# A change to a kernel

A Trainium2 kernel in Tile. Each change is traced through the code before it is run; then its result is given, and at the end why.

## The inputs

From the reference program:

~~~python
D_MODEL = 2048
BATCH = 1
SEQ = 256
DEPTH = 2
DEC_BATCH = 8
DEC_SEQ = 4
PAST_LEN = 1024
PAGE_SIZE = 128
N_A_LAYERS = DEPTH // 2
N_B_LAYERS = DEPTH - N_A_LAYERS
HGRN_EXPAND = 128
HGRN_HEADS = D_MODEL // HGRN_EXPAND
HGRN_DK = HGRN_EXPAND
HGRN_DV = D_MODEL // HGRN_HEADS
HGRN_WIDTH = HGRN_HEADS * HGRN_DK
HGRN_CHUNK = 16
ATTN_HEAD_DIM = 64
ATTN_Q_HEADS = D_MODEL // ATTN_HEAD_DIM
ATTN_KV_HEADS = max(1, ATTN_Q_HEADS // 8)
ATTN_GROUP = ATTN_Q_HEADS // ATTN_KV_HEADS
WINDOW = 128
ROT_DIM = ATTN_HEAD_DIM // 4
ROPE_THETA = 500000.0
D_FF = int(math.ceil(8 * D_MODEL / 3 / 256)) * 256
RMS_EPS = 1e-6
kernel_name = "yoco_hgrn2_swa_sink_decode_step"
_drawn_inputs = setup_inputs
def setup_inputs(seed: int = 0) -> dict:
    key = jax.random.key(seed)
    ks = jax.random.split(key, 24)
    f32 = jnp.float32
    def w(k, shape, fan_in):
        return jax.random.normal(k, shape, f32) * (fan_in ** -0.5)
    def gain(k, shape):
        return 1.0 + 0.02 * jax.random.normal(k, shape, f32)
    w_buf = min(WINDOW, PAST_LEN)
    return {
        "x_prompt": jax.random.normal(ks[0], (BATCH, SEQ, D_MODEL), f32),
        "x_sample": jax.random.normal(ks[1], (DEC_BATCH, DEC_SEQ, D_MODEL), f32),
        "state_hgrn": jax.random.normal(ks[2], (N_A_LAYERS, DEC_BATCH, HGRN_HEADS, HGRN_DK, HGRN_DV), f32),
        "cache_k_win": jax.random.normal(ks[3], (DEC_BATCH, w_buf, ATTN_KV_HEADS, ATTN_HEAD_DIM), f32),
        "cache_v_win": jax.random.normal(ks[4], (DEC_BATCH, w_buf, ATTN_KV_HEADS, ATTN_HEAD_DIM), f32),
        "norm_mix_pre": gain(ks[5], (DEPTH, D_MODEL)),
        "norm_mix_post": gain(ks[6], (DEPTH, D_MODEL)),
        "norm_ffn_pre": gain(ks[7], (DEPTH, D_MODEL)),
        "norm_ffn_post": gain(ks[8], (DEPTH, D_MODEL)),
        "hgrn_w_in": w(ks[9], (N_A_LAYERS, D_MODEL, 4 * HGRN_WIDTH), D_MODEL),
        "hgrn_lower_bounds": jax.random.normal(ks[10], (N_A_LAYERS + 1, HGRN_WIDTH), f32),
        "hgrn_g_norm": gain(ks[11], (N_A_LAYERS, HGRN_HEADS * HGRN_DV)),
        "hgrn_w_out": w(ks[12], (N_A_LAYERS, HGRN_WIDTH, D_MODEL), HGRN_WIDTH),
        "kv_norm": gain(ks[13], (D_MODEL,)),
        "w_kv": w(ks[14], (D_MODEL, 2 * ATTN_KV_HEADS * ATTN_HEAD_DIM), D_MODEL),
        "attn_w_q": w(ks[15], (N_B_LAYERS, D_MODEL, ATTN_Q_HEADS * ATTN_HEAD_DIM), D_MODEL),
        "attn_sinks": 0.5 * jax.random.normal(ks[16], (N_B_LAYERS, ATTN_Q_HEADS), f32),
        "attn_w_out": w(ks[17], (N_B_LAYERS, ATTN_Q_HEADS * ATTN_HEAD_DIM, D_MODEL), ATTN_Q_HEADS * ATTN_HEAD_DIM),
        "ffn_w_gate_up": w(ks[18], (DEPTH, D_MODEL, 2 * D_FF), D_MODEL),
        "ffn_w_down": w(ks[19], (DEPTH, D_FF, D_MODEL), D_FF),
    }
def setup_inputs(seed=0):
    import zlib
    import numpy as np
    out = dict(_drawn_inputs(seed))
    spreads = {}
    factors = {'norm_ffn_post': 3.258,
     'hgrn_g_norm': 2.737,
     'kv_norm': 20.877,
     'attn_sinks': 14.122,
     'cache_k_win': 8.0,
     'cache_v_win': 8.0}
    for name, (base, spread) in spreads.items():
        noise = np.random.default_rng([zlib.crc32(name.encode()), seed]).standard_normal(out[name].shape)
        drawn = base * np.exp(spread * noise) if base else spread * noise
        out[name] = __import__('jax').numpy.asarray(drawn.astype(out[name].dtype))
    for name, factor in factors.items():
        out[name] = (out[name] * factor).astype(out[name].dtype)
    return out
~~~

## The kernel

This version passes the check below. Parts that the changes do not touch are left out, as marked.

~~~python
from collections import deque
from contextlib import ExitStack
import numpy as np
import concourse.bass as bass
import concourse.bacc as bacc
import concourse.tile as tile
from concourse import mybir
from concourse.bass_utils import run_bass_kernel_spmd
F32 = mybir.dt.float32
F32R = mybir.dt.float32r
BF16 = mybir.dt.bfloat16
U8 = mybir.dt.uint8
AF = mybir.ActivationFunctionType
ALU = mybir.AluOpType
P = 128
D = 2048
KT = D // P
TP = 256
NB = 8
TS = 32
NT = TP + TS
H = 16
DFF = 5632
NF = DFF // P
HD = 64
NPAIR = 2
WIN = 128
PAST = 1024
EPS = 1e-6
NEG = -1.0e30
ROT = 16
THETA = 500000.0
LEVELS = (1, 2, 4, 8, 16, 32, 64)
ORDER = np.concatenate([np.arange(P), np.arange(TP - 1, P - 1, -1)])
NL = len(LEVELS)
LOW = 5
KQ = 4 * P + 2 * TS
NMASK = LOW * TS + (NL - LOW) * P + P + 2 * TS
FFN_PARTS = (16, 16, 12)
PROJ_BANKS = 5
LEAD = 4
LOOK = 4
ND1, W1, ND2, W2 = 12, 2, 24, 3
XDELAY = 16
REC_DELAY = 2
SPACE = 3
WORK = 10
SQ = 2
CUT_A, CUT_B = 8, 8
PACE = 1
STEADY = 3
TL = 4
LAG = 1
RDEL, RPER, HDEL = 0, 2, 2
H2, H3, SLOAD = 13, 9, 5
W0 = 0
QB, OB = 1, 2
VB0, VBN = 4, 2
NDV, TURN = 2, 2
DEC0, DECN = 5, 4
L0, PD0, PP0 = 2, 1, 2
VIA_PE = (1, 2, 4, 5)
PTB, YA, YB = 1, 2, 2
SPLIT, SPLIT0 = 2, 2
GD, GP = 3, 2
BL = 2
WARM = 22
WARM0 = 8
EARLY = 2
TAIL = 2
MANUAL = {mybir.EngineType.PE, mybir.EngineType.Activation}
G_MIX_PRE, G_MIX_POST, G_FFN_PRE, G_FFN_POST = 0, 32, 64, 96
G_KV, G_GN, G_LB = 128, 144, 160
NG = 192
def weight_plan(I):
    plan = []
    for hd in range(H):
        plan += [I["w_in"][hd, c] for c in range(KT // 2)]
    def out(name, cuts):
        for k0, n in cuts:
            for mg in range(4):
                plan.extend(I[name][mg, k0 // 2 + c] for c in range(n // 2))
    def ffn(l):
        base = 0
        for n in FFN_PARTS:
            for g in range(n // 2):
                plan.extend(I["w_gu"][l, base // 2 + g, c] for c in range(KT // 2))
            for mg in range(4):
                plan.extend(I["w_dn"][l, mg, base // 2 + c] for c in range(n // 2))
            base += n
    def queries(qg):
        plan.extend(I["w_q"][qg, c] for c in range(KT // 2))
    out("w_oh", ((0, CUT_A), (CUT_A, KT - CUT_A)))
    ffn(0)
    queries(0)
    queries(1)
    plan.extend(I["w_kv"][c] for c in range(KT // 2))
    queries(2)
    queries(3)
    out("w_oa", ((0, CUT_B), (CUT_B, KT - CUT_B)))
    ffn(1)
    return plan
def trunk(tc, I, O):
    nc = tc.nc
    ctx = ExitStack()
    const = ctx.enter_context(tc.tile_pool(name="const", bufs=1))
    xa = ctx.enter_context(tc.tile_pool(name="xa", bufs=4))
    wr = ctx.enter_context(tc.tile_pool(name="wr", bufs=3))
    wh = ctx.enter_context(tc.tile_pool(name="wh", bufs=LEAD + 1))
    wl = ctx.enter_context(tc.tile_pool(name="wl", bufs=LEAD + 1))
    sc = ctx.enter_context(tc.tile_pool(name="sc", bufs=2))
    pp = ctx.enter_context(tc.tile_pool(name="pp", bufs=PROJ_BANKS, space=bass.MemoryType.PSUM))
    pm = ctx.enter_context(tc.tile_pool(name="pm", bufs=8 - PROJ_BANKS, space=bass.MemoryType.PSUM))
    ctx.enter_context(tc.manual_schedule(engines=MANUAL))
    def mm(out, lhsT, rhs, start, stop):
        nc.tensor.matmul(out, lhsT, rhs, start=start, stop=stop, skip_group_check=True)
    def strided(t, start, dims):
        return bass.AP(t.tensor, t.offset + start, [t.ap[0], *dims])
    def small():
        return pm.tile([P, 512], F32, tag="pm", name="pm")
    def warm(n, rhs):
        ps = small()
        for _ in range(n):
            mm(ps[:, :rhs.shape[-1]], rhs[:, :P], rhs, True, True)
    def work(name):
        return sc.tile([P, NT], F32, tag="w", name=name, bufs=WORK)
    both = const.tile([P, NG + KT * NT], F32, name="both")
    gains, h = both[:, :NG], both[:, NG:].rearrange("p (k n) -> p k n", k=KT)
    def load_x(queue, k0, k1):
        a, b = NG * (k0 > 0) + NT * k0, NG + NT * k1
        queue.dma_start(both[:, a:b], I["x"][:, a:b])
    load_x(nc.scalar, 0, 1)
    load_x(nc.scalar, 1, 2)
    early = sc.tile([P, P], BF16, tag="nms", name="early", bufs=1)
    nc.vector.memset(early, 1.0)
    ident = const.tile([P, P], F32, name="ident")
    ones = const.tile([P, P], F32, name="ones")
    nc.vector.memset(ones, 1.0)
    epsb = const.tile([P, 1], F32, name="epsb")
    nc.vector.memset(epsb, EPS)
    tasks = []
    clock = [0]
    def launch(gen, delay=0, period=1, late=False):
        task = [clock[0] + 1 + delay, period, gen, late]
        tasks.append(task)
        return task
    def step(task):
        try:
            next(task[2])
            task[0] = clock[0] + task[1]
        except StopIteration:
            tasks.remove(task)
    def tick():
        clock[0] += 1
        for task in sorted(tasks, key=lambda t: t[3]):
            if task in tasks and task[0] <= clock[0]:
                step(task)
    def finish(task):
        while task in tasks:
            step(task)
    def drain():
        while tasks:
            tick()
    plan = weight_plan(I)
    ready = deque()
    lows = deque()
    count = [0, 0]
    borrowed = []
    def split_next():
        n = count[0]
        raw = borrowed[n] if n < EARLY else wr.tile([P, 2, 512], F32, tag="raw", name="raw")
        hi = wh.tile([P, 2, 512], F32R, tag="hi", name="hi")
        lo = wl.tile([P, 2, 512], F32R, tag="lo", name="lo")
        flat = [z.rearrange("p a b -> p (a b)") for z in (raw, hi, lo)]
        cuts = ((0, 256, 512, 1024), (0, 512, 1024))[n] if n < EARLY else (0, 1024)
        pieces = [[z[:, c0:c1] for z in flat] for c0, c1 in zip(cuts, cuts[1:])]
        for (c0, c1), (r, _, _) in zip(zip(cuts, cuts[1:]), pieces):
            nc.sync.dma_start(r, plan[n][:, c0:c1])
        for r, u, l in pieces:
            nc.scalar.copy(u, r)
            lows.append(lambda r=r, u=u, l=l: nc.vector.tensor_sub(l, r, u.bitcast(F32)))
        ready.append((hi, lo))
        count[0] += 1
    def next_weights(lead):
        lead = min(lead, 1 + count[1] // 2)
        while count[0] < min(len(plan), count[1] + 1 + lead):
            while lows and len(lows) > LAG - 1:
                lows.popleft()()
            split_next()
        while lows and len(ready) - len(lows) < 1 + (lead > LAG):
            lows.popleft()()
        count[1] += 1
        return ready.popleft()
    def project(nk, xs, done, prep=None, each=None, lead=STEADY, look=LOOK):
        accs = [pp.tile([P, 512], F32, tag="acc", name="acc")[:, :NT] for _ in range(4)]
        ahead = 0
        tail = TAIL if each is not None else 0
        def passes(kt, ms, hi, lo):
            xh, xl = xs(kt)
            ws = [[w[:, kt % 2, m * P:(m + 1) * P] for w in (hi, lo)] for m in ms]
            for m, (w1, w2) in zip(ms, ws):
                mm(accs[m], w1, xh, kt == 0, False)
                if count[1] > EARLY:
                    mm(accs[m], w2, xh, False, False)
            for m, (w1, w2) in zip(ms, ws):
                mm(accs[m], w1, xl, False, kt == nk - 1)
            if count[1] <= EARLY:
                for m, (w1, w2) in zip(ms, ws):
                    mm(accs[m], w2, xh, False, False)
        for c in range(nk // 2 - tail):
            while prep is not None and ahead < min(nk, 2 * c + look):
                prep(ahead)
                ahead += 1
            w = next_weights(lead)
            for kt in (2 * c, 2 * c + 1):
                if prep is not None:
                    passes(kt, range(4), *w)
                else:
                    for m in range(4):
                        passes(kt, [m], *w)
                if kt == nk - 1:
                    done(accs)
                tick()
        if tail:
            kts = range(nk - 2 * tail, nk)
            ws = [next_weights(TL - n) for n in range(tail)]
            for m in range(4):
                for kt in kts:
                    passes(kt, [m], *ws[(kt - kts[0]) // 2])
                each(m, accs[m])
                for _ in range(tail // 2):
                    tick()
    def unload(accs):
        out = []
        for a in accs:
            t = work("un")
            nc.scalar.copy(t, a)
            out.append(t)
        return out
    def operand():
        return xa.tile([P, 8, 2, NT], F32R, tag="xa", name="xa")
    def mix_tile():
        return operand().bitcast(F32).rearrange("p a b n -> p (a b) n")
    def picker(tiles, base=0):
        return lambda kt: (tiles[(base + kt) // 8][:, (base + kt) % 8, 0, :], tiles[(base + kt) // 8][:, (base + kt) % 8, 1, :])
    def make_x(tiles, kt, gcol):
        xh, xl = picker(tiles)(kt)
        g = gains[:, gcol + kt:gcol + kt + 1]
        for c in parts(1 if kt else SPLIT0):
            nc.scalar.activation(xh[:, c], h[:, kt, c], AF.Identity, scale=g)
        def low():
            nc.vector.scalar_tensor_tensor(xl, h[:, kt, :], g, xh.bitcast(F32), op0=ALU.mult, op1=ALU.subtract)
        return low
    def root_tables(name="abs_reciprocal_sqrt_and_small"):
        nc.scalar.preload_act_table_set(name)
    def rsqrt_mean(out, y0, ms, totals, n):
        cuts = parts(len(totals))
        for c, total in zip(cuts, totals):
            nc.scalar.activation(y0[:, c], total, AF.Abs_reciprocal_sqrt, bias=epsb, scale=1.0 / n)
        for c, total in zip(cuts, totals):
            nc.vector.scalar_tensor_tensor(ms[:, c], total, n * EPS, y0[:, c], op0=ALU.add, op1=ALU.mult)
        for c in cuts:
            nc.vector.scalar_tensor_tensor(ms[:, c], ms[:, c], -0.5 / n, y0[:, c], op0=ALU.mult, op1=ALU.mult)
        for c in cuts:
            nc.vector.scalar_tensor_tensor(out[:, c], ms[:, c], 1.5, y0[:, c], op0=ALU.add, op1=ALU.mult)
    def parts(n):
        return [slice(NT // n * z, NT // n * (z + 1)) for z in range(n)]
    class Norm:
        def __init__(self, name):
            self.r = sc.tile([P, NT], F32, tag=name, name=name, bufs=1)
            self.ss = sc.tile([P, 2, NT], F32, tag="ss", name="ss", bufs=1)
            self.n = 0
            self.ps = None
            self.kept = None
        def square(self, src):
            if self.n == 0:
                nc.scalar.activation(self.ss, src, AF.Square)
                self.n = 1
                return lambda: None
            sq = sc.tile([P, 2, NT], F32, tag="sq", name="sq", bufs=SQ)
            nc.scalar.activation(sq, src, AF.Square)
            return lambda: nc.vector.tensor_add(self.ss, self.ss, sq)
        def square_one(self, src):
            sq = sc.tile([P, 2, NT], F32, tag="sq", name="sq", bufs=SQ)
            nc.scalar.activation(sq[:, 0, :], src, AF.Square)
            return lambda: nc.vector.tensor_add(self.ss[:, 0, :], self.ss[:, 0, :], sq[:, 0, :])
        def keep(self, src):
            self.kept = sc.tile([P, 2, NT], F32, tag="sq", name="sq", bufs=SQ)
            nc.scalar.activation(self.kept[:, 0, :], src, AF.Square)
        def fold(self):
            nc.vector.tensor_add(self.ss[:, 0, :], self.ss[:, 0, :], self.ss[:, 1, :])
        def flush(self, n=1):
            self.ps = [small()[:, :NT // n] for _ in range(n)]
            for c, ps in zip(parts(n), self.ps):
                mm(ps, ones, self.ss[:, 0, c], True, False)
            for c, ps in zip(parts(n), self.ps):
                if self.kept is not None:
                    mm(ps, ones, self.kept[:, 0, c], False, False)
        def tail(self, src):
            sq = sc.tile([P, 2, NT], F32, tag="sq", name="sq", bufs=SQ)
            for c, ps in zip(parts(len(self.ps)), self.ps):
                nc.scalar.activation(sq[:, 0, c], src[:, c], AF.Square)
                mm(ps, ones, sq[:, 0, c], False, True)
        def finish(self):
            ms = sc.tile([P, NT], F32, tag="nms", name="nms", bufs=1)
            y0 = sc.tile([P, NT], F32, tag="ny0", name="ny0", bufs=1)
            rsqrt_mean(self.r, y0, ms, self.ps, D)
    def pre_norm(wait, delay=0, pace=None):
        norm = Norm("rpre")
        pending = []
        def run():
            add = None
            for kt in range(0, KT, 2):
                nxt = norm.square(h[:, kt:kt + 2, :])
                if add is not None:
                    add()
                add = nxt
                for _ in range(pace or PACE):
                    yield
            add()
            norm.fold()
            for _ in range(wait):
                yield
            norm.flush()
            norm.finish()
            for f in pending:
                f()
        return norm.r, launch(run(), delay=delay), pending
    def gain(mix, gcol, kt):
        nc.scalar.activation(mix[:, kt, :], mix[:, kt, :], AF.Identity, scale=gains[:, gcol + kt:gcol + kt + 1])
    def post_norm(mix, norm, gcol, then):
        norm.finish()
        for kt in range(13, KT):
            gain(mix, gcol, kt)
        xlows = deque()
        def prep(kt):
            if kt == 0:
                for k in range(2):
                    for c in parts(SPLIT0):
                        nc.vector.tensor_mul(mix[:, k, c], mix[:, k, c], norm.r[:, c])
                    for c in parts(SPLIT0):
                        nc.vector.tensor_add(h[:, k, c], h[:, k, c], mix[:, k, c])
            elif kt % 2 == 0:
                two, hh = mix[:, kt:kt + 2, :], h[:, kt:kt + 2, :]
                nc.vector.tensor_mul(two, two, norm.r.unsqueeze(1).broadcast_to([P, 2, NT]))
                xlows.popleft()()
                nc.vector.tensor_add(hh, hh, two)
                if xlows:
                    xlows.popleft()()
            xlows.append(then(kt))
            if kt == 1:
                xlows.popleft()()
            if kt == KT - 1:
                while xlows:
                    xlows.popleft()()
        return prep
    def partial(pick, n, mix, first, norm=None, gcol=None, fill=None):
        add = None
        def each(m, acc):
            nonlocal add
            dst = mix[:, 12 + m, :]
            if add is not None:
                add()
                add = None
            for c in parts(1 if m < 3 else SPLIT):
                nc.vector.tensor_add(dst[:, c], acc[:, c], dst[:, c])
            if m < 2:
                add = norm.square_one(dst)
                if m == 0:
                    gain(mix, gcol, 12)
            elif m == 2:
                norm.keep(dst)
            else:
                norm.flush(SPLIT)
                norm.tail(dst)
                if fill is not None:
                    fill(2 * len(VIA_PE))
                else:
                    warm(WARM, pick(0)[0])
        for mg in range(4):
            def done(accs):
                dsts = [mix[:, 4 * mg + m, :] for m in range(4)]
                for m in range(4):
                    if first:
                        nc.scalar.copy(dsts[m], accs[m])
                    else:
                        nc.vector.tensor_add(dsts[m], accs[m], dsts[m])
                if norm is not None:
                    def squares(k):
                        one, two = norm.square(mix[:, k:k + 2, :]), norm.square(mix[:, k + 2:k + 4, :])
                        yield
                        one()
                        two()
                        for kt in range(k, k + 4):
                            gain(mix, gcol, kt)
                            if kt % 2:
                                yield
                        if k == 8:
                            norm.fold()
                    launch(squares(4 * mg))
            project(n, pick, done, each=each if norm is not None and mg == 3 else None)
    def ffn(x, r, rtask, pending, mix, prep, gcol, fill=None):
        def gate(accs, pick, g, free=False):
            t1s, t2s = [], []
            for a in range(2):
                t1 = work("f1")
                nc.vector.tensor_mul(t1, accs[2 * a], r)
                nc.scalar.activation(t1, t1, AF.Silu)
                t2 = work("f2")
                nc.vector.tensor_mul(t2, accs[2 * a + 1], r)
                t1s.append(t1)
                t2s.append(t2)
            def rest():
                for a in range(2):
                    nc.vector.tensor_mul(t2s[a], t2s[a], t1s[a])
                    nc.scalar.copy(pick(2 * g + a)[0], t2s[a])
                yield
                for a in range(2):
                    ah, al = pick(2 * g + a)
                    nc.vector.tensor_sub(al, t2s[a], ah.bitcast(F32))
            launch(rest())
        norm = Norm("rpost")
        for pi, n in enumerate(FFN_PARTS):
            act = [operand() for _ in range((n + 7) // 8)]
            pick = picker(act)
            for g in range(n // 2):
                if pi == 0 and g == 0:
                    def done(accs):
                        raw = unload(accs)
                        pending.append(lambda: gate(raw, pick, 0))
                    project(KT, picker(x), done, prep, lead=BL)
                else:
                    def done(accs):
                        finish(rtask)
                        gate(accs, pick, g)
                    project(KT, picker(x), done)
            last = pi == len(FFN_PARTS) - 1
            if last:
                root_tables()
            partial(pick, n, mix, pi == 0, norm if last else None, gcol, fill)
        return norm
    def out_proj(o, mix, cut, gcol):
        norm = Norm("rpost")
        partial(picker(o), cut, mix, True)
        drain()
        partial(picker(o, cut), KT - cut, mix, False, norm, gcol)
        return norm
    root_tables("exp_and_others")
    ps = small()
    for _ in range(WARM0):
        mm(ps.rearrange("p (a b) -> p a b", a=4), early, early.unsqueeze(1).broadcast_to([P, 4, P]), True, True)
    x = [operand(), operand()]
    lb = const.tile([P, 3, H], F32, name="lb")
    def first_x(kt):
        if kt % 2 == 0 and kt > 0:
            load_x(nc.sync, kt, kt + 2)
        if kt == 0:
            xh, xl = picker(x)(0)
            g = gains[:, G_MIX_PRE:G_MIX_PRE + 1]
            nc.vector.tensor_scalar_mul(xh, h[:, 0, :], g)
            nc.vector.scalar_tensor_tensor(xl, h[:, 0, :], g, xh.bitcast(F32), op0=ALU.mult, op1=ALU.subtract)
            lows.popleft()()
            lows.popleft()()
        else:
            make_x(x, kt, G_MIX_PRE)()
            if kt == 1:
                lows.popleft()()
    def lower_bound():
        b0, b1 = gains[:, G_LB:G_LB + H], gains[:, G_LB + H:G_LB + 2 * H]
        nc.vector.tensor_max(lb[:, 0, :], b0, b1)
        nc.vector.tensor_sub(lb[:, 1, :], b0, lb[:, 0, :])
        nc.vector.tensor_sub(lb[:, 2, :], b1, lb[:, 0, :])
        yield
        nc.scalar.activation(lb[:, 1:3, :], lb[:, 1:3, :], AF.Exp)
        yield
        nc.vector.tensor_add(lb[:, 0, :], lb[:, 1, :], lb[:, 2, :])
        nc.vector.reciprocal(lb[:, 0, :], lb[:, 0, :])
        nc.vector.tensor_mul(lb[:, 0, :], lb[:, 1, :], lb[:, 0, :])
        nc.vector.tensor_scalar(lb[:, 1, :], lb[:, 0, :], -1.0, 1.0, op0=ALU.mult, op1=ALU.add)
    with tc.tile_pool(name="hg", bufs=2) as hg:
        borrowed.extend(hg.tile([P, 2, 512], F32, tag=tag, name="raw", bufs=1) for tag in ("s0", "vb"))
        split_next()
        lmask = hg.tile([P, LOW, TS], U8, name="lmask", bufs=1)
        wmask = hg.tile([P, NL - LOW, P], U8, name="wmask", bufs=1)
        qmask = hg.tile([TS, 2, TS // 2], U8, name="qmask", bufs=1)
        imask = hg.tile([TS, TS], U8, name="imask", bufs=1)
        eyes = hg.tile([P, 2, TS], F32, name="eyes", bufs=1)
        second = hg.tile([P, P], U8, name="second", bufs=1)
        bmask = hg.tile([P, NB + 4], F32, name="bmask", bufs=1)
        scp = hg.tile([P, 2 * P], F32, name="scp", bufs=1)
        scs = hg.tile([P, TS], F32, name="scs", bufs=1)
        nc.gpsimd.memset(scs, 0.0)
        vs = hg.tile([P, P], F32, name="vs", bufs=1)
        nc.gpsimd.memset(vs, 0.0)
        def constants():
            wide = hg.tile([P, NMASK], mybir.dt.int32, tag="vb", name="wide", bufs=1)
# ... lines 497 to 509 left out
        ones_r = hg.tile([P, P], F32R, name="ones_r", bufs=1)
        nc.vector.tensor_copy(ones_r, ones)
        o_op = [operand(), operand()]
        o_pick = picker(o_op)
        batch = []
        def gate_norm(items):
            y0 = hg.tile([P, 2, NT], F32, tag="y0", name="y0", bufs=1)
            yh = hg.tile([P, 2, NT], F32R, tag="yh", name="yh", bufs=1)
            yl = hg.tile([P, 2, NT], F32R, tag="ms", name="yl", bufs=1)
# ... lines 519 to 528 left out
            ms = hg.tile([P, 2, NT], F32, tag="ms", name="ms", bufs=1)
# ... lines 530 to 545 left out
        def evacuate(hd, accs, r):
            fg = hg.tile([P, NT], F32, tag="fg", name="fg", bufs=QB)
            kq = hg.tile([P, KQ], F32, tag="kq", name="kq", bufs=QB)
            gs = hg.tile([P, NT], F32, tag="gs", name="gs", bufs=3)
# ... lines 550 to 561 left out
        def recurrence(hd, delay, q, fg, kq, v, gs):
            ks, qs, q1 = kq[:, 4 * P:4 * P + TS], kq[:, 4 * P + TS:], kq[:, P:2 * P]
            s0 = hg.tile([P, NB, P], F32, tag="s0", name="s0", bufs=1)
            (nc.gpsimd if hd else nc.sync).dma_start(s0, I["s0"][hd])
            rv = hg.tile([P, 3, TS], F32, tag="rep", name="rep", bufs=QB)
# ... lines 567 to 574 left out
            tt = hg.tile([P, NT], F32, tag="tt", name="tt", bufs=QB)
            Ts = [fg]
            toff = 0
            def pair():
                nonlocal toff
                B = LEVELS[len(Ts) - 1]
                nb = (NT if B < 4 else TP) // (2 * B)
                Tv = Ts[-1][:, :2 * nb].rearrange("p (j two) -> p j two", two=2)
                Tn = tt[:, toff:toff + nb]
                toff += nb
                nc.vector.tensor_mul(Tn, Tv[:, :, 0], Tv[:, :, 1])
                Ts.append(Tn)
            def decay(*bs):
                t4 = Ts[2][:, TP // 4:NT // 4]
                for b in bs:
                    nc.scalar.activation(s0[:, b, :], s0[:, b, :], AF.Identity, scale=t4[:, b:b + 1])
            kms, qms = [], []
            def halves(li):
                B = LEVELS[li]
                return strided(kq, 0, [(2 * P + B, 2), (2 * B, P // B), (1, B)])
            def queries(li):
                B = LEVELS[li]
                return strided(kq, P, [(P + B, 2), (2 * B, P // (2 * B)), (1, B)])
            def merge(li):
                B = LEVELS[li]
                km = hg.tile([P, P], F32, tag="km", name="km", bufs=LOW + 1)
                nc.scalar.copy(km.rearrange("p (j s b) -> p j s b", s=2, b=B), strided(kq, 0, [(2 * B, P // (2 * B)), (3 * P + B, 2), (1, B)]))
                kms.append(km)
                qm = hg.tile([P, P], F32, tag="qm", name="qm", bufs=LOW + 1)
                nc.scalar.copy(qm.rearrange("p (s j b) -> p s j b", s=2, b=B), queries(li))
                qms.append(qm)
            def scale(li):
                B = LEVELS[li]
                nc.vector.tensor_mul(halves(li), halves(li), strided(Ts[li], 1, [(-1, 2), (2, P // B), (0, B)]))
            few = hg.tile([P, 2, 2, TS], F32, tag="few", name="few", bufs=1)
            def sample_scale(li):
                B = LEVELS[li]
                n = TS // (2 * B)
                nc.scalar.copy(few[:, li].rearrange("p a c -> p (a c)"), kq[:, 4 * P:])
                kv = strided(kq, 4 * P, [(TS + B, 2), (2 * B, n), (1, B)])
                nc.vector.tensor_mul(kv, kv, strided(Ts[li], TP // B + 1, [(-1, 2), (2, n), (0, B)]))
            def put(li, data):
                B = LEVELS[li]
                n = P // (2 * B)
                nc.vector.copy_predicated(strided(scp, P, [(B - P, 2), (2 * B, n), (1, B)]),
                                          wmask[:, li - LOW].rearrange("p (s j b) -> p s j b", s=2, b=B),
                                          data.unsqueeze(1).unsqueeze(2).broadcast_to([P, 2, n, B]))
# ... lines 622 to 638 left out
            rk = hg.tile([P, 3, TS], F32, tag="rep", name="rep", bufs=QB)
# ... lines 640 to 643 left out
            vt = hg.tile([P, 2, P], F32, tag="vt", name="vt", bufs=1)
            v3 = hg.tile([3 * TS, P], F32R, tag="v3", name="v3", bufs=1)
# ... lines 646 to 650 left out
            vb = hg.tile([3 * TS, NB, P], F32R, tag="vb", name="vb", bufs=1)
            def spread(b0, b1):
                nc.vector.tensor_tensor(vb[:, b0:b1], v3.bitcast(F32).unsqueeze(1).broadcast_to([3 * TS, b1 - b0, P]),
                                        bmask[:3 * TS, b0:b1].unsqueeze(2).broadcast_to([3 * TS, b1 - b0, P]), op=ALU.mult)
# ... lines 655 to 664 left out
            k3 = hg.tile([3 * TS, P], F32R, tag="k3", name="k3", bufs=1)
# ... lines 666 to 698 left out
            cs = hg.tile([P, 2, TS], F32, tag="cs", name="cs", bufs=1)
            nc.vector.tensor_mul(cs, ps[:, :2 * TS].rearrange("p (t c) -> p t c", t=2), eyes)
            for li in range(LOW):
                B = LEVELS[li]
# ... lines 703 to 711 left out
            every = hg.tile([P, P], F32, tag="every", name="every", bufs=1)
# ... lines 713 to 724 left out
            def state(half):
                ps = small()
                mm(ps.rearrange("p (b c) -> p b c", b=4), k3, vb[:, 4 * half:4 * half + 4, :], True, True)
                sh = s0[:, 4 * half:4 * half + 4, :].rearrange("p b c -> p (b c)")
                nc.vector.tensor_add(sh, ps, sh)
# ... lines 730 to 734 left out
            ktk = hg.tile([P, 2, P], F32, tag="ktk", name="ktk", bufs=1)
# ... lines 736 to 739 left out
            smid = hg.tile([P, P], F32, tag="smid", name="smid", bufs=1)
# ... lines 741 to 746 left out
            for t in range(2):
                mm(po[:, t * P:(t + 1) * P], vt[:, t, :], scp[:, t * P:(t + 1) * P], t == 0, t == 0)
            mm(po[:, TP:NT], vs, scs, False, True)
            mm(po[:, P:TP], smid, q1, False, True)
            o_sb = hg.tile([P, NT], F32, tag="o", name="o", bufs=OB)
            nc.scalar.copy(o_sb, po[:, :NT])
# ... lines 753 to 755 left out
            ps = small()
            mm(ps[:, :P], ktk[:, 1, :], vt[:, 1, :], True, True)
            nc.vector.scalar_tensor_tensor(smid, smid, Ts[NL][:, 1:2], ps[:, :P], op0=ALU.mult, op1=ALU.add)
            nc.gpsimd.dma_start(O["sp"][hd], smid)
            batch.append((hd, o_sb, gs))
            if len(batch) == 2:
                items = list(batch)
                batch.clear()
                launch(gate_norm(items), delay=GD, period=GP)
        r, rtask, pending = pre_norm(W0, PD0, PP0)
        launch(lower_bound(), delay=2)
        launch(constants(), delay=12)
        task = None
        for hd in range(H):
            def begin(hd, accs, delay):
                nonlocal task
                if task is not None:
                    finish(task)
                vals = evacuate(hd, accs, r)
                task = launch(recurrence(hd, delay, *vals))
            def done(accs):
                if hd == 0:
                    raw = unload(accs)
                    pending.append(lambda: begin(0, raw, REC_DELAY))
                else:
                    finish(rtask)
                    begin(hd, accs, REC_DELAY)
            project(KT, picker(x), done, first_x if hd == 0 else None, look=L0 if hd == 0 else LOOK)
        mix = mix_tile()
        norm = out_proj(o_op, mix, CUT_A, G_MIX_POST)
    x = [operand(), operand()]
    prep = post_norm(mix, norm, G_MIX_POST, lambda kt, x=x: make_x(x, kt, G_FFN_PRE))
    r, rtask, pending = pre_norm(W1, ND1)
    with tc.tile_pool(name="mixa", bufs=1) as mp:
        mix = mp.tile([P, KT, NT], F32, name="mix")
        norm = ffn(x, r, rtask, pending, mix, prep, G_FFN_POST)
        x = [operand(), operand()]
        prep = post_norm(mix, norm, G_FFN_POST, lambda kt, x=x: make_x(x, kt, G_MIX_PRE + KT))
        r, rtask, pending = pre_norm(W2, ND2)
        xkv = [operand(), operand()]
        def make_xkv():
            low = None
            for kt in range(KT):
                nxt = make_x(xkv, kt, G_KV)
                if low is not None:
                    low()
                low = nxt
                yield
            low()
        xtask = launch(make_xkv(), delay=XDELAY)
        raw = [None] * 4
        def done(accs):
            raw[0] = unload(accs)
        project(KT, picker(x), done, prep, lead=BL)
    with tc.tile_pool(name="at", bufs=2) as at:
        tab = at.tile([P, 2, NT], F32, name="tab", bufs=1)
        nc.gpsimd.dma_start(tab, I["rope"])
        pmask = at.tile([P, P], F32, name="pmask", bufs=1)
        nc.gpsimd.dma_start(pmask, I["pmask"])
        newer = at.tile([P, P], U8, name="newer", bufs=1)
        wide = at.tile([P, P], mybir.dt.int32, tag="kc", name="wide", bufs=1)
        nc.gpsimd.dma_start(wide, I["newer"])
        def narrow():
            nc.vector.tensor_copy(newer, wide)
            yield
        launch(narrow(), delay=6)
        older = at.tile([P, P], F32, name="older", bufs=1)
        nc.gpsimd.dma_start(older, I["older"])
        smask = at.tile([P, 192], F32, name="smask", bufs=1)
        nc.gpsimd.dma_start(smask, I["smask"])
        sink_p = at.tile([P, NPAIR, 8, 2], F32, name="sink_p", bufs=1)
        nc.gpsimd.dma_start(sink_p, I["sink_p"])
        sink_s = at.tile([P, NPAIR, 2], F32, name="sink_s", bufs=1)
        nc.gpsimd.dma_start(sink_s, I["sink_s"])
        perm = [(i + 8) % 16 if i < 16 else i for i in range(32)]
        kk = at.tile([P, NPAIR, P + NT], F32, name="kk", bufs=1)
        vtok = at.tile([P, 3, 4 * HD], F32, name="vtok", bufs=1)
        vnew = at.tile([P, 4 * HD], F32, name="vnew", bufs=1)
        pnew = at.tile([P, 2, 2 * P], F32, name="pnew", bufs=1)
        nc.gpsimd.memset(vnew, 0.0)
        nc.gpsimd.memset(pnew, 0.0)
        qs = [at.tile([P, NB, 8, 4], F32, tag="qs", name="qs") for _ in range(NPAIR)]
        def rotate(acc, scale):
            t1, t2 = work("t1"), work("t2")
            nc.vector.stream_shuffle(t2, acc, perm)
            nc.vector.scalar_tensor_tensor(t1, acc, scale, tab[:, 0, :], op0=ALU.mult, op1=ALU.mult)
            def rest():
                nc.vector.scalar_tensor_tensor(t2, t2, scale, tab[:, 1, :], op0=ALU.mult, op1=ALU.mult)
                return t1, t2
            return rest
        def evacuate_kv(accs):
            rest = [rotate(accs[a], 1.0) for a in range(2)]
            vv = []
            back = at.tile([P, 2, P], F32, tag="kc", name="back", bufs=1)
# ... lines 850 to 861 left out
            def turn():
                for _ in range(TURN):
                    yield
                for a in range(2):
                    v = vv[a]
                    ps = small()
                    for t, tile in enumerate((v[:, :P], back[:, a, :], v[:, P:TP])):
                        nc.tensor.transpose(ps[:, t * P:(t + 1) * P], tile, ident)
                    nc.tensor.transpose(ps[:TS, 3 * P:], v[:, TP:NT], ident)
                    nc.scalar.copy(vtok[:, :, a * P:(a + 1) * P], ps[:, :3 * P].rearrange("p (a b) -> p a b", a=3))
                    nc.scalar.copy(vnew[:TS, a * P:(a + 1) * P], ps[:TS, 3 * P:])
            launch(turn())
        def evacuate_q(qgs):
            for qg in qgs:
                pair = qg // 2
                for m in range(4):
                    j = 4 * (qg % 2) + m
                    t1, t2 = rotate(raw[qg][m], HD ** -0.5)()
                    q = at.tile([P, TP], F32, tag="q", name="q", bufs=8)
                    nc.vector.tensor_add(q, t1[:, :TP], t2[:, :TP])
                    nc.vector.tensor_add(qs[pair][:, :, j, :], t1[:, TP:].rearrange("p (b i) -> p b i", b=NB), t2[:, TP:].rearrange("p (b i) -> p b i", b=NB))
                    heads[qg].append((pair, j, q))
                    yield
        def softmax_top(mx, sink):
            st = at.tile([P, 3, 4], F32, tag="st", name="st", bufs=3)
            m2, s2 = [z.rearrange("p (a b) -> p a b", a=2) for z in (mx, st[:, 1, :])]
            sink = sink.unsqueeze(2).broadcast_to([P, 2, 2])
            nc.vector.tensor_max(m2, m2, sink)
            nc.vector.tensor_sub(s2, sink, m2)
            nc.vector.tensor_scalar_mul(mx, mx, -1.0)
            return st
# ... lines 893 to 906 left out
        def add_max(out, ps, mask, acc):
            nc.vector.tensor_tensor_reduce(out, ps, mask, 1.0, 0.0, ALU.add, ALU.max, accum_out=acc)
        def prompt_heads(pair, j, q):
            s = at.tile([P, 2, 2, P], F32, tag="s", name="s")
            mx = at.tile([P, 4], F32, tag="mx", name="mx", bufs=3)
# ... lines 912 to 929 left out
            pt = at.tile([P, 2, 3, P], F32, tag="pt", name="pt", bufs=PTB)
# ... lines 931 to 946 left out
        def sample_heads(pair, qs):
            qv = qs.rearrange("p b j i -> p (b j i)")
            kc = at.tile([P, NB, WIN], F32, tag="kc", name="kc", bufs=1)
            nc.gpsimd.dma_start(kc, I["kc"][pair])
            vc = at.tile([P, NB, 2 * HD], F32, tag="vc", name="vc", bufs=1)
# ... lines 952 to 954 left out
            s = at.tile([P, 4, 160], F32, tag="ssm", name="ssm", bufs=1)
            mx = at.tile([P, 4], F32, tag="mx", name="mx", bufs=3)
# ... lines 957 to 974 left out
            pt = at.tile([P, 2, 2 * P], F32, tag="kc", name="pts", bufs=1)
# ... lines 976 to 999 left out
        def head(qg, m):
            yield from prompt_heads(*heads[qg][m])
        def start_heads(qgs, delay, skip):
            for n, (qg, m) in enumerate((qg, m) for qg in qgs for m in range(4)):
                if n == skip:
                    launch(sample_heads(qg // 2, qs[qg // 2]), delay=delay + SPACE * n - SLOAD)
                launch(head(qg, m), delay=delay + SPACE * (n + (n >= skip)))
        heads = [[] for _ in range(4)]
        def first():
            for z in range(2):
                nc.vector.tensor_mul(tab[:, z, :], tab[:, z, :], r)
            launch(evacuate_q((0, 1)), delay=RDEL, period=RPER)
        pending.append(first)
        def done(accs):
            raw[1] = unload(accs)
        project(KT, picker(x), done)
        def done(accs):
            finish(rtask)
            evacuate_kv(unload(accs))
        project(KT, picker(xkv), done)
        o_op = [operand(), operand()]
        start_heads((0, 1), HDEL, 4)
        def done(accs):
            raw[2] = unload(accs)
            launch(evacuate_q((2,)))
        project(KT, picker(x), done)
        start_heads((2,), H2, 4)
        def done(accs):
            raw[3] = unload(accs)
            launch(evacuate_q((3,)))
        project(KT, picker(x), done)
        start_heads((3,), H3, 2)
        mix = mix_tile()
        norm = out_proj(o_op, mix, CUT_B, G_MIX_POST + KT)
    x = [operand(), operand()]
    prep = post_norm(mix, norm, G_MIX_POST + KT, lambda kt, x=x: make_x(x, kt, G_FFN_PRE + KT))
    r, rtask, pending = pre_norm(W1, ND1)
    with tc.tile_pool(name="mixb", bufs=1) as mp:
        mix = mp.tile([P, KT, NT], F32, name="mix")
        sums = []
        def fill(n):
            for _ in range(n):
                z = len(sums)
                t = 2 * VIA_PE[z // 2] + z % 2
                ps = (pp.tile([P, 512], F32, tag="acc", name="acc") if z < PROJ_BANKS else small())[:, :NT]
                mm(ps, ident, h[:, t, :], True, False)
                sums.append(ps)
        norm = ffn(x, r, rtask, pending, mix, prep, G_FFN_POST + KT, fill)
        norm.finish()
        for kt in range(13, KT):
            gain(mix, G_FFN_POST + KT, kt)
        for pr in range(KT // 2):
            n = 1 if pr in (0, KT // 2 - 1) else 2
            for kt in range(2 * pr, 2 * pr + 2, n):
                two, hh = mix[:, kt:kt + n, :], h[:, kt:kt + n, :]
                nc.vector.tensor_mul(two, two, norm.r.unsqueeze(1).broadcast_to([P, n, NT]))
                if pr in VIA_PE:
                    for t in (kt, kt + 1):
                        z = 2 * VIA_PE.index(pr) + t % 2
                        mm(sums[z], ident, mix[:, t, :], False, True)
                        nc.scalar.copy(h[:, t, :], sums[z])
                else:
                    nc.vector.tensor_add(hh, hh, two)
                nc.sync.dma_start(O["y"][:, kt:kt + n, :], hh)
        drain()
    ctx.close()
def chunks(w, mt):
    k, m = w.shape
    ng = len(mt) // 4
    t = w.reshape(k // 256, 2, P, m // P, P)[:, :, :, mt, :].reshape(k // 256, 2, P, ng, 512)
    return np.ascontiguousarray(t.transpose(3, 0, 2, 1, 4)).reshape(ng, k // 256, P, 1024)
def cols(v):
    return np.asarray(v).reshape(-1, KT, P).transpose(2, 0, 1).reshape(P, -1)
def shape_constants():
    c = {}
# ... lines 1075 to 1078 left out
    def scores(B, c):
        return (s // (2 * B) % (c.shape[1] // (2 * B)) == c // (2 * B)) & (s // B % 2 != c // B % 2)
    masks = []
    for li, B in enumerate(LEVELS):
# ... lines 1083 to 1091 left out
    seq = np.tile(np.arange(TS)[:, None] // 4 == np.arange(NB)[None, :], (4, 1))
    c["bmask"] = np.concatenate([seq, s // TS == np.arange(4)[None, :]], 1).astype(np.float32)
    pos = np.concatenate([ORDER, np.tile(PAST + np.arange(4), NB)]).astype(np.float32)
# ... lines 1095 to 1113 left out
def kernel(**inputs):
    a = {n: np.asarray(v) for n, v in inputs.items()}
    A = shape_constants()
    xs = np.concatenate([a["x_prompt"].reshape(TP, D)[ORDER], a["x_sample"].reshape(TS, D)], 0)
# ... lines 1118 to 1140 left out
    I = {n: nc.dram_tensor(n + "_in", v.shape, mybir.dt.from_np(v.dtype), kind="ExternalInput").ap() for n, v in A.items()}
    O = {n: nc.dram_tensor(n + "_out", s, F32, kind="ExternalOutput").ap() for n, s in outs.items()}
# ... lines 1143 to 1145 left out
    R = {n: np.asarray(res[n + "_out"]).reshape(s) for n, s in outs.items()}
# ... lines 1147 to 1155 left out
~~~

## The check

Each version is built for the chip and then run in the instruction-level simulator with its race detector on. The run must end, and the outputs must be finite and agree with the reference within bounds. A version can fail by a data race, a semaphore race, a deadlock, NaN or inf, wrong values, a read of memory that it has not written, or a refusal by the build. The simulator fills memory that was never written with NaN and refuses most reads of bytes that still belong to an earlier tile. Tile gives a tile its slot at its first write; tiles of one tag take their slots in the order in which the code first writes them, while other ready work may be reordered; a deadlock over slots is found when the kernel is built.

## Change 1, to the kernel above

~~~diff
--- before.py
+++ after.py
@@ -64,7 +64,7 @@
 SPLIT, SPLIT0 = 2, 2
 GD, GP = 3, 2
 BL = 2
-WARM = 22
+WARM = 10
 WARM0 = 8
 EARLY = 2
 TAIL = 2
@@ -122,8 +122,8 @@
         ps = small()
         for _ in range(n):
             mm(ps[:, :rhs.shape[-1]], rhs[:, :P], rhs, True, True)
-    def work(name):
-        return sc.tile([P, NT], F32, tag="w", name=name, bufs=WORK)
+    def work(name, dt=F32):
+        return sc.tile([P, NT], dt, tag="w", name=name, bufs=WORK)
     both = const.tile([P, NG + KT * NT], F32, name="both")
     gains, h = both[:, :NG], both[:, NG:].rearrange("p (k n) -> p k n", k=KT)
     def load_x(queue, k0, k1):
@@ -191,15 +191,15 @@
             lows.popleft()()
         count[1] += 1
         return ready.popleft()
-    def project(nk, xs, done, prep=None, each=None, lead=STEADY, look=LOOK):
+    def project(nk, xs, done, prep=None, each=None, lead=STEADY, look=LOOK, near=LOOK, ahead_part=None):
         accs = [pp.tile([P, 512], F32, tag="acc", name="acc")[:, :NT] for _ in range(4)]
         ahead = 0
         tail = TAIL if each is not None else 0
         def passes(kt, ms, hi, lo):
-            xh, xl = xs(kt)
+            xh, xl = xs(kt) if kt or ahead_part is None else ahead_part[2:4]
             ws = [[w[:, kt % 2, m * P:(m + 1) * P] for w in (hi, lo)] for m in ms]
             for m, (w1, w2) in zip(ms, ws):
-                mm(accs[m], w1, xh, kt == 0, False)
+                mm(accs[m], w1, xh, kt == 0 and ahead_part is None, False)
                 if count[1] > EARLY:
                     mm(accs[m], w2, xh, False, False)
             for m, (w1, w2) in zip(ms, ws):
@@ -208,7 +208,17 @@
                 for m, (w1, w2) in zip(ms, ws):
                     mm(accs[m], w2, xh, False, False)
         for c in range(nk // 2 - tail):
-            while prep is not None and ahead < min(nk, 2 * c + look):
+            if c == 0 and ahead_part is not None:
+                while lows and len(ready) - len(lows) < 1:
+                    lows.popleft()()
+                gh, gl = ahead_part[:2]
+                ws = [[w[:, 0, m * P:(m + 1) * P] for w in ready[0]] for m in range(4)]
+                for m, (w1, w2) in enumerate(ws):
+                    mm(accs[m], w1, gh, True, False)
+                    mm(accs[m], w2, gh, False, False)
+                    mm(accs[m], w1, gl, False, False)
+                warm(WARM, gh)
+            while prep is not None and ahead < min(nk, 2 * c + (look if c else min(look, near))):
                 prep(ahead)
                 ahead += 1
             w = next_weights(lead)
@@ -328,18 +338,30 @@
         return norm.r, launch(run(), delay=delay), pending
     def gain(mix, gcol, kt):
         nc.scalar.activation(mix[:, kt, :], mix[:, kt, :], AF.Identity, scale=gains[:, gcol + kt:gcol + kt + 1])
-    def post_norm(mix, norm, gcol, then):
+    def prepare(mix, gcol, gnext):
+        g = gains[:, gnext:gnext + 1]
+        gh, gl, mg = work("gh", F32R), work("gl", F32R), work("mg")
+        nc.scalar.activation(gh, h[:, 0, :], AF.Identity, scale=g)
+        nc.vector.scalar_tensor_tensor(gl, h[:, 0, :], g, gh.bitcast(F32), op0=ALU.mult, op1=ALU.subtract)
+        nc.scalar.activation(mg, mix[:, 0, :], AF.Identity, scale=g)
+        return gh, gl, work("th", F32R), work("tl", F32R), mg
+    def post_norm(mix, norm, gcol, then, part):
+        th, tl, mg = part[2:]
         norm.finish()
         for kt in range(13, KT):
             gain(mix, gcol, kt)
         xlows = deque()
         def prep(kt):
             if kt == 0:
-                for k in range(2):
-                    for c in parts(SPLIT0):
-                        nc.vector.tensor_mul(mix[:, k, c], mix[:, k, c], norm.r[:, c])
-                    for c in parts(SPLIT0):
-                        nc.vector.tensor_add(h[:, k, c], h[:, k, c], mix[:, k, c])
+                for c in parts(SPLIT0):
+                    nc.vector.tensor_mul(th[:, c], mg[:, c], norm.r[:, c])
+                for c in parts(SPLIT0):
+                    nc.vector.tensor_mul(mix[:, 1, c], mix[:, 1, c], norm.r[:, c])
+                for c in parts(SPLIT0):
+                    nc.vector.tensor_add(h[:, 1, c], h[:, 1, c], mix[:, 1, c])
+                nc.vector.tensor_mul(mg, mg, norm.r)
+                nc.vector.tensor_sub(tl, mg, th.bitcast(F32))
+                return
             elif kt % 2 == 0:
                 two, hh = mix[:, kt:kt + 2, :], h[:, kt:kt + 2, :]
                 nc.vector.tensor_mul(two, two, norm.r.unsqueeze(1).broadcast_to([P, 2, NT]))
@@ -348,13 +370,15 @@
                 if xlows:
                     xlows.popleft()()
             xlows.append(then(kt))
-            if kt == 1:
-                xlows.popleft()()
+            if kt == 5:
+                nc.vector.tensor_mul(mix[:, 0, :], mix[:, 0, :], norm.r)
+                nc.vector.tensor_add(h[:, 0, :], h[:, 0, :], mix[:, 0, :])
+                xlows.append(then(0))
             if kt == KT - 1:
                 while xlows:
                     xlows.popleft()()
         return prep
-    def partial(pick, n, mix, first, norm=None, gcol=None, fill=None):
+    def partial(pick, n, mix, first, norm=None, gcol=None, fill=None, gnext=None):
         add = None
         def each(m, acc):
             nonlocal add
@@ -375,8 +399,6 @@
                 norm.tail(dst)
                 if fill is not None:
                     fill(2 * len(VIA_PE))
-                else:
-                    warm(WARM, pick(0)[0])
         for mg in range(4):
             def done(accs):
                 dsts = [mix[:, 4 * mg + m, :] for m in range(4)]
@@ -398,8 +420,10 @@
                         if k == 8:
                             norm.fold()
                     launch(squares(4 * mg))
+            if gnext is not None and mg == 3:
+                norm.part = prepare(mix, gcol, gnext)
             project(n, pick, done, each=each if norm is not None and mg == 3 else None)
-    def ffn(x, r, rtask, pending, mix, prep, gcol, fill=None):
+    def ffn(x, r, rtask, pending, mix, prep, gcol, part, gnext=None, fill=None):
         def gate(accs, pick, g, free=False):
             t1s, t2s = [], []
             for a in range(2):
@@ -428,7 +452,7 @@
                     def done(accs):
                         raw = unload(accs)
                         pending.append(lambda: gate(raw, pick, 0))
-                    project(KT, picker(x), done, prep, lead=BL)
+                    project(KT, picker(x), done, prep, lead=BL, ahead_part=part)
                 else:
                     def done(accs):
                         finish(rtask)
@@ -437,13 +461,14 @@
             last = pi == len(FFN_PARTS) - 1
             if last:
                 root_tables()
-            partial(pick, n, mix, pi == 0, norm if last else None, gcol, fill)
+            partial(pick, n, mix, pi == 0, norm if last else None, gcol, fill, gnext if last else None)
         return norm
-    def out_proj(o, mix, cut, gcol):
+    def out_proj(o, mix, cut, gcol, gnext):
         norm = Norm("rpost")
         partial(picker(o), cut, mix, True)
         drain()
-        partial(picker(o, cut), KT - cut, mix, False, norm, gcol)
+        root_tables()
+        partial(picker(o, cut), KT - cut, mix, False, norm, gcol, None, gnext)
         return norm
     root_tables("exp_and_others")
     ps = small()
@@ -780,17 +805,19 @@
                 else:
                     finish(rtask)
                     begin(hd, accs, REC_DELAY)
-            project(KT, picker(x), done, first_x if hd == 0 else None, look=L0 if hd == 0 else LOOK)
+            project(KT, picker(x), done, first_x if hd == 0 else None, near=L0)
         mix = mix_tile()
-        norm = out_proj(o_op, mix, CUT_A, G_MIX_POST)
+        norm = out_proj(o_op, mix, CUT_A, G_MIX_POST, G_FFN_PRE)
     x = [operand(), operand()]
-    prep = post_norm(mix, norm, G_MIX_POST, lambda kt, x=x: make_x(x, kt, G_FFN_PRE))
+    prep = post_norm(mix, norm, G_MIX_POST, lambda kt, x=x: make_x(x, kt, G_FFN_PRE), norm.part)
     r, rtask, pending = pre_norm(W1, ND1)
     with tc.tile_pool(name="mixa", bufs=1) as mp:
         mix = mp.tile([P, KT, NT], F32, name="mix")
-        norm = ffn(x, r, rtask, pending, mix, prep, G_FFN_POST)
+        part = norm.part
+        norm = ffn(x, r, rtask, pending, mix, prep, G_FFN_POST, part, G_MIX_PRE + KT)
+        part = norm.part
         x = [operand(), operand()]
-        prep = post_norm(mix, norm, G_FFN_POST, lambda kt, x=x: make_x(x, kt, G_MIX_PRE + KT))
+        prep = post_norm(mix, norm, G_FFN_POST, lambda kt, x=x: make_x(x, kt, G_MIX_PRE + KT), norm.part)
         r, rtask, pending = pre_norm(W2, ND2)
         xkv = [operand(), operand()]
         def make_xkv():
@@ -806,7 +833,7 @@
         raw = [None] * 4
         def done(accs):
             raw[0] = unload(accs)
-        project(KT, picker(x), done, prep, lead=BL)
+        project(KT, picker(x), done, prep, lead=BL, ahead_part=part)
     with tc.tile_pool(name="at", bufs=2) as at:
         tab = at.tile([P, 2, NT], F32, name="tab", bufs=1)
         nc.gpsimd.dma_start(tab, I["rope"])
@@ -1030,9 +1057,9 @@
         project(KT, picker(x), done)
         start_heads((3,), H3, 2)
         mix = mix_tile()
-        norm = out_proj(o_op, mix, CUT_B, G_MIX_POST + KT)
+        norm = out_proj(o_op, mix, CUT_B, G_MIX_POST + KT, G_FFN_PRE + KT)
     x = [operand(), operand()]
-    prep = post_norm(mix, norm, G_MIX_POST + KT, lambda kt, x=x: make_x(x, kt, G_FFN_PRE + KT))
+    prep = post_norm(mix, norm, G_MIX_POST + KT, lambda kt, x=x: make_x(x, kt, G_FFN_PRE + KT), norm.part)
     r, rtask, pending = pre_norm(W1, ND1)
     with tc.tile_pool(name="mixb", bufs=1) as mp:
         mix = mp.tile([P, KT, NT], F32, name="mix")
@@ -1044,7 +1071,7 @@
                 ps = (pp.tile([P, 512], F32, tag="acc", name="acc") if z < PROJ_BANKS else small())[:, :NT]
                 mm(ps, ident, h[:, t, :], True, False)
                 sums.append(ps)
-        norm = ffn(x, r, rtask, pending, mix, prep, G_FFN_POST + KT, fill)
+        norm = ffn(x, r, rtask, pending, mix, prep, G_FFN_POST + KT, norm.part, None, fill)
         norm.finish()
         for kt in range(13, KT):
             gain(mix, G_FFN_POST + KT, kt)
~~~

### Trace

1. The hunks, in order.
- `WARM` goes from 22 to 10.
- `work` takes a dtype; tag "w", 10 slots.
- `project` gains `near` and `ahead_part`. At kt 0 it reads `th, tl` with start False. An early block at c == 0 multiplies `ready[0]` by `gh, gl` into the four "acc" banks, then calls `warm`.
- `prepare` makes five "w" tiles: gh, gl, mg, th, tl.
- `prep(0)` writes th, tl, mg, `mix[:, 1]` and `h[:, 1]`. The update of `h[:, 0]` and `then(0)` move to kt 5, and the pop at kt 1 is removed.
- `partial` drops `warm` and calls `prepare` before mg 3.
- `ffn` and `out_proj` pass `part` and `gnext`; `out_proj` adds `root_tables()`.
- The head loop passes `near=L0`; the call sites are updated.

2. The algebra. The old operand for kt 0 is g·(h0 + mix0·r). The new one is g·h0 (gh + gl) plus g·mix0·r (th + tl).
Is `mix[:, 0]` final and gained when `prepare` reads it? `squares(0)` is launched in `done` of mg 0 and calls `gain` for kt 0 at its second step. mg 1 and mg 2 each give 8 ticks in `out_proj` (nk 8) and 12 in the last FFN part, so the gain is traced before mg 3. `h[:, 0]` still holds the old residual there, because its update now sits in `prep(5)`. The sum matches.

3. PSUM flags. The early block runs `mm(accs[m], w1, gh, True, False)` first on each accumulator, and each accumulator is its own tile. The Trainium skill, "PSUM — Partial Sum Buffer", states that a start matmul clears the written-bits of only the bank that holds its output. `warm` writes a "pm" tile, so the acc bits stay set. The kt 0 passes have start False and add th, tl. `count[1] > EARLY` holds long before this point, so the `w2` products are issued.

4. Weights for the early block. Is `ready[0]` present, with its low half traced? The preceding tail calls `next_weights(4)` then `next_weights(3)`, leaving 3 entries in `ready`. `while lows and len(ready) - len(lows) < 1` finds the oldest low already popped. `next_weights(BL)` then pops the same pair, and `w[:, 0, ...]` is the kt 0 half.

5. `xlows`. prep(0) returns with []. prep(1) appends low1. prep(2) pops low1, finds the deque empty at `if xlows`, appends low2. prep(3) gives [2, 3]. prep(4) pops both and appends 4. prep(5) gives [4, 5, 0]. prep(6) pops 4 and 5, giving [0, 6]. prep(7) gives [0, 6, 7]. prep(8) pops 0 and 6, giving [7, 8]. prep(9) gives [7, 8, 9]; prep(10) pops 7 and 8. From there one low trails.
With look 4, preps 0–3 precede c = 0, preps 4–5 precede c = 1, 6–7 c = 2, 8–9 c = 3, 10–11 c = 4, 12–13 c = 5, 14–15 c = 6.
- c = 0 needs low1, popped in prep(2). c = 1 needs 2 and 3, popped in prep(4). c = 2 needs 4 and 5, popped in prep(6).
- c = 3 runs kt 6 and kt 7. low6 is popped in prep(8). low7 is popped only in prep(10), which is traced before c = 4.

In the passing code prep(8) popped 6 and 7; the inserted low0 pushes low7 back.

6. Following low7. `passes(7, range(4), ...)` runs `mm(accs[m], w1, xl, False, kt == nk - 1)` with `xl = tiles[0][:, 7, 1, :]`. The only writer of those bytes is `low()` from `make_x(x, 7, ...)`, and it is traced after this matmul. The tile `x[0]` is new from `x = [operand(), operand()]` and owns its slot from the write of xh1. Tile derives its dependencies from trace order, so it sees a read and then a write, and orders the write behind the read. The matmul therefore reads bytes that this tile has not written.
What do they hold? Tag "xa" has 4 slots. The first x takes two and `o_op` takes two. `mix_tile()` reuses one slot of the first x, and the new `x[0]` takes the other. There `[:, 7, 1, :]` is the low part of kt 7 or kt 15 of the head-loop x, an earlier tile's data. The simulator refuses such a read. This happens on every schedule, in the first project of `ffn` for layer 0. The later odd indices share the fault: low9 is popped in prep(12) while c = 4 reads it, low11 in prep(14) while c = 5 reads it. low13 is flushed in prep(15), in time for c = 6.

7. `h[:, 0]` against `pre_norm`. With delay `ND1` = 12 the first square is traced at tick 13; prep(5) comes after tick 2. `make_xkv` (delay 16) and ND2 = 24 lie later still. These reads see the updated residual.

8. Slots of tag "w". Five of ten are held from `prepare` until c = 0 of the next project; `unload` takes four at kt 15, when the five are spent. Is there a slot cycle? gh, gl and mg are written in `prepare`; th and tl in prep(0). No "w" tile is first written in between, since `each`, `squares` and `norm.finish` use "sq", "nms" and "ny0". Earlier "w" tiles of `gate` are released during mg 0, by `rest()`. In `out_proj`, `drain()` precedes `prepare`. Use of "w" inside the partly left out `evacuate` and `evacuate_kv` is not visible.

9. Slots in PSUM. The early block needs four "acc" banks of five; the previous accumulators are released by the `tensor_add` in `each`, which depends on no later PE work. `warm` takes the third "pm" slot while the two `norm.ps` tiles are live. In the final FFN, `gnext` is None and `fill` is unchanged.

10. Operand legality. gh is written by ScalarE as F32R, gl, th and tl by VectorE as F32R, all in SBUF, full 128 partitions, start quadrant 0. In the early block the moving operands are 288 columns, within one bank. `warm` uses `gh[:, :128]` as stationary. Whether the builder objects to F32 and F32R tiles under one tag the Trainium skill does not say; the sizes are equal at 1152 bytes per partition.

11. `tl = mg·r − th`: th is computed from mg before `tensor_mul(mg, mg, norm.r)` overwrites it, and Tile places that write-after-read wait. For head 0, `near=L0` gives look 2 at c = 0 and 4 afterwards, which traces `first_x` earlier, with each `load_x` still ahead of its `make_x`.

12. Weighing. Steps 2–5 and 7–11 show no printed line that stops the build or breaks earlier. Step 6 is certain: the matmul for kt 7 in the first FFN project reads the low half of `x[0]` before its writer is traced, in a slot that still holds the previous x. A stale low half would shift values only slightly, but the refused read comes first. The forecast is a failure by a read of another tile's data.

Verdict before the run: it reads memory that it has not written, or goes out of bounds (chance of passing: 6 in 100).

### Result

The version read memory that it had not written, or went out of bounds.

~~~text
RuntimeError: Attempt to read data for sbuf tensor xa_8494 (id: 1125) accessed memory that's potentially conflicting with
  - xa_102 (line 251, 
~~~

## Trying a fix

Step 6 found it: the refused tile `xa_8494` is likely the new `x[0]`, and `xa_102`, allocated at line 251, an earlier "xa" tile; the message is cut there. The low half of kt 0 must leave the queue, which also mends low9, low11 and the other `post_norm` calls.

~~~diff
--- before.py
+++ after.py
@@ -374,5 +374,5 @@
                 nc.vector.tensor_mul(mix[:, 0, :], mix[:, 0, :], norm.r)
                 nc.vector.tensor_add(h[:, 0, :], h[:, 0, :], mix[:, 0, :])
-                xlows.append(then(0))
+                then(0)()
             if kt == KT - 1:
                 while xlows:
~~~

With low0 written at once in prep(5), the queue keeps [4, 5]; prep(6) pops both, prep(8) pops 6 and 7, prep(10) pops 8 and 9, and so on, each before the pass that reads it. The half of kt 0 is first read by the second project. No tile or slot is added. What remains is a fault hidden behind this one, in the five "w" tiles or the early block, which steps 3, 8 and 9 found sound as far as printed. Chance of passing: 88 in 100.

The patched version passed the check.

The run confirms the repair at all three `post_norm` calls, which share this `prep`; it was not run on a chip. The patch cures the fault and gives up the delay between the high and low half of kt 0. "must leave the queue" is too strong: popping low0 as a third entry in prep(6) would also put low7 in time. No other printed place shows the slip.

## Why change 1 failed

Tile orders a write and a read of the same bytes as the code traces them, so a low half is safe for a matmul only if its write is traced first. In the kernel before the change, each pair of preps queued two lows and from prep(4) on the even prep popped two, so prep(8) wrote low7 before c = 3. A chip would be harmed too: kt 7, 9 and 11 would multiply stale SBUF bytes; the size of the error is not run.

The trace in hindsight. Step 5 decided it, with "the inserted low0 pushes low7 back", and step 6 followed it to the matmul; both hold on a recount. Step 8's "Five of ten are held from `prepare`" is loose: a slot is taken at the first write, so three are taken in `prepare` and the other two only in prep(0), as the same step says further on. Step 6's choice of slot, the one the head-loop x left, is not settled by the message, and step 12's "would shift values only slightly" rests on it and was not run. Step 8 left the "w" use in `evacuate` and `evacuate_kv` open, step 10 the F32 and F32R tiles under one tag. The patched version keeps those lines and passed, so both doubts are settled for this check.

To carry over. When a change adds an entry to a queue of deferred writes that is popped a fixed number of times per trip, recount the pops for every index and confirm that each write is traced before the instruction that reads its bytes.
